# A change to a kernel

A Trainium2 kernel in raw Bass. Each change is traced through the code before it is run; then its result is given, and at the end why.

## The inputs

From the reference program:

~~~python
D_MODEL = 1024
BATCH = 1
SEQ = 256
DEPTH = 2
GRID_W = 64
CTX_LEN = 256
NORM_EPS = 1e-6
ROPE_THETA = 10000.0
Q_BLOCK = 128
GDN_HEADS = 8
GDN_DK = 64
GDN_DV = 64
GDN_CONV = 5
GDN_CHUNK = 64
GDN_QK_W = GDN_HEADS * GDN_DK
GDN_V_W = GDN_HEADS * GDN_DV
MLA_HEADS = 8
MLA_NOPE = 64
MLA_ROPE = 32
MLA_V = 64
MLA_Q_LORA = 256
MLA_KV_LORA = 128
NA_HEADS = 8
NA_DIM = 64
NA_WIN_H = 8
NA_WIN_W = 16
NA_W = NA_HEADS * NA_DIM
GQA_HEADS = 8
GQA_KV_HEADS = 2
GQA_DIM = 64
D_FF = -(-(8 * D_MODEL) // (3 * 256)) * 256
EVEN_SPLITS = (2 * GDN_QK_W + GDN_V_W, GDN_V_W, 2 * GDN_HEADS, 2 * GDN_HEADS, MLA_Q_LORA, MLA_KV_LORA, MLA_ROPE)
ODD_SPLITS = (NA_W, NA_W, NA_W, GQA_HEADS * GQA_DIM, GQA_KV_HEADS * GQA_DIM, GQA_KV_HEADS * GQA_DIM)
IN_EVEN = sum(EVEN_SPLITS)
IN_ODD = sum(ODD_SPLITS)
MIX_EVEN = GDN_V_W + MLA_HEADS * MLA_V
MIX_ODD = NA_W + GQA_HEADS * GQA_DIM
N_EVEN = (DEPTH + 1) // 2
N_ODD = DEPTH // 2
HEAD_DIM = 64
ATTN_WIDTH = D_MODEL // 2
KV_HEADS = 2
def setup_inputs(seed=0):
    out = dict(first_inputs(seed))
    for name, value in second_inputs(seed + 1).items():
        if name != "x":
            out[name + "_2"] = value
    return out
def setup_inputs(seed=0):
    import zlib
    import numpy as np
    out = dict(_drawn_inputs(seed))
    spreads = {}
    factors = {'mla_q_norm': 4.703,
     'mla_kv_norm': 2.98,
     'na_rpb': 12.351,
     'gqa_q_norm': 4.458,
     'gqa_k_norm': 4.477,
     'conv_ln_b_2': 4.665,
     'gdn_out_norm': 2.921}
    for name, (base, spread) in spreads.items():
        noise = np.random.default_rng([zlib.crc32(name.encode()), seed]).standard_normal(out[name].shape)
        drawn = base * np.exp(spread * noise) if base else spread * noise
        out[name] = jnp.asarray(drawn.astype(out[name].dtype))
    for name, factor in factors.items():
        out[name] = (out[name] * factor).astype(out[name].dtype)
    return out
~~~

## The kernel

This version passes the check below. Parts that the changes do not touch are left out, as marked.

~~~python
from contextlib import ExitStack
from dataclasses import dataclass
import concourse.bass as bass
from concourse import mybir
import numpy as np
F32 = mybir.dt.float32
I32 = mybir.dt.int32
ALU = mybir.AluOpType
ACT = mybir.ActivationFunctionType
AX = mybir.AxisListType.X
P = 128
D = 1024
KT = D // P
S = 256
# ... lines 15 to 21 left out
HEADS = 8
# ... lines 23 to 29 left out
def columns(width, start=0):
# ... lines 31 to 38 left out
def pack_tiles(w, tiles, rows=None):
# ... lines 40 to 134 left out
    same = (i // CHUNK) == (j // CHUNK)
# ... lines 136 to 144 left out
        for lv in range(6):
# ... lines 146 to 179 left out
    at, out = 0, {}
# ... lines 181 to 210 left out
        self.sem, self.n = sem, 0
    def reserve(self, k):
        b = self.n
        self.n += k
        return b
# ... lines 216 to 219 left out
class Plan:
    ENGINES = ("sync", "gpsimd", "scalar", "vector", "tensor")
    def __init__(self, nc, ctx, const_at, vector_at, n_blocks):
# ... lines 223 to 230 left out
        self.psum = ctx.enter_context(nc.psum_tensor("banks", [P, 8, 512], F32))
# ... lines 232 to 236 left out
    def sbuf(self, name, n, dt=F32):
        return self.ctx.enter_context(self.nc.sbuf_tensor(name, [P, n], dt))[:, :]
    def counter(self, name):
        if name not in self.counters:
            self.counters[name] = Counter(self.ctx.enter_context(self.nc.semaphore(name)))
        return self.counters[name]
    def c(self, name):
        at, n = self.const_at[name]
        return self.const[:, at:at + n]
    def v(self, name):
        at, n = self.vector_at[name]
        return self.vec[:, at:at + n]
    def bank(self, n, width=512):
        return self.psum[:, n, 0:width]
# ... lines 251 to 275 left out
def matmul_stage(K, n_m, n_k, rhs, T, evac, deps, who=None, k_ready=None, rows=None, banks=(0, 1, 2, 3), squares=False):
# ... lines 277 to 279 left out
    after = []
# ... lines 281 to 323 left out
    K.add(tensor=tensor, scalar=taker("scalar"), vector=sum_squares if squares else taker("vector"))
# ... lines 325 to 330 left out
def token_stage(K, n_k, width, lhs, n_t, evac, deps, banks=(0, 1, 2, 3)):
# ... lines 332 to 346 left out
    K.add(tensor=tensor, scalar=scalar)
# ... lines 348 to 351 left out
    sg = {c: K.counter(c) for c in counts}
    at = {c: sg[c].reserve(x) for c, x in counts.items()}
# ... lines 354 to 381 left out
    K.add(scalar=scalar, tensor=tensor, vector=vector)
# ... lines 383 to 405 left out
    K.add(scalar=scalar, tensor=tensor, vector=vector)
    return applied, ap, [(applied, ap + KT)]
def root_table(K):
    K.add(scalar=lambda act: act.activation(K.spare, K.c("eps"), ACT.Sqrt))
def modulated_norm(K, h, T, lo, gain, shift, out, deps, src_ready=None, beside=None, spread_bank=4):
    shifted = K.counter("shifted")
    b = shifted.reserve(KT)
    halves = range(lo // S, 2) if T == T2 or lo else range(2)
# ... lines 414 to 431 left out
    K.add(scalar=scalar)
    return (lambda k: [(shifted, b + k + 1)]), [(shifted, b + KT)]
def residual(K, h, T, lo, y, gain, deps):
    halves = range(lo // S, 2)
# ... lines 436 to 449 left out
class Modulation:
    def __init__(self, K, layer, n, silu, mod, product_bank, turned_bank, row=None, split=None, first_bank=None):
        self.K, self.layer, self.n, self.silu, self.mod = K, layer, n, silu, mod
        self.banks, self.split, self.first_bank = (product_bank, turned_bank), split or KT, first_bank
        self.sig = [K.counter(x) for x in ("mod_product", "mod_kept", "mod_turned", "mod_added")]
        self.at = [x.reserve(m) for x, m in zip(self.sig, (KT, 2 if split else 1, 1, 1))]
# ... lines 456 to 458 left out
        self.row = K.root[:, self.at[1] % 2, :] if row is None else row
    def reserve(self, lo, hi):
        for k in range(lo, hi):
            self.first.append(self.K.next_blocks(16, (self.sig[0], self.at[0] + k + 1)))
    def after(self, i):
        return [(self.sig[i], self.at[i] + (KT, 1 if self.split == KT else 2, 1, 1)[i])]
    def keep_first(self, act):
        act.wait_ge(self.sig[0].sem, self.at[0] + self.split)
        act.activation(self.row, self.K.bank(self.first_bank), ACT.Copy).then_inc(self.sig[1].sem, 1)
# ... lines 468 to 482 left out
    def keep(self, act):
# ... lines 484 to 486 left out
        act.activation(self.row, self.K.bank(self.banks[0]), ACT.Copy).then_inc(self.sig[1].sem, 1)
# ... lines 488 to 492 left out
    def add(self, dve):
        need(dve, self.after(2))
        bias = self.K.v("b_mod").rearrange("p (l n j m) -> p l n j m", l=2, n=3, j=4)[:, self.layer, self.n]
        two = self.K.bank(self.banks[1]).rearrange("p (m j c x) -> p j m c x", m=4, j=4, c=2)[:, :, :, :, 0]
        out = self.mod[:, self.layer, 16 * self.n:16 * self.n + 16, :].rearrange("p (j m) c -> p j m c", j=4)
        dve.tensor_tensor(out=out, in0=two, in1=bc(bias, 3, 2), op=ALU.add).then_inc(self.sig[3].sem, 1)
def first_norm(K, h, piece, gains, gain, shift, out, tokens_ready, rest_of_constants):
    counts = {"squared": KT, "summed": 1, "rooted": 1, "row_inverses": 1, "n_unit": KT, "n_gains": 1, "n_by_scalar": KT // 2, "n_by_vector": KT // 2}
    sg = {n: K.counter(n) for n in counts}
    at = {n: sg[n].reserve(c) for n, c in counts.items()}
    r = K.inverse[:, 0, :]
    halves = lambda k: [(out[:, k, hf * S:hf * S + S], gain(k, hf), shift(k, hf)) for hf in range(2)]
# ... lines 505 to 517 left out
        act.activation(r, K.bank(5), ACT.Sqrt, bias=K.c("eps"), scale=1.0 / D).then_inc(sg["rooted"].sem, 1)
# ... lines 519 to 541 left out
    K.add(tensor=tensor, scalar=scalar, vector=vector)
# ... lines 543 to 549 left out
    K.add(vector=vector)
# ... lines 551 to 559 left out
def attention_stage(K, rounds, outs, deps, buf, beside=None):
# ... lines 561 to 563 left out
    sg = {x: K.counter(x) for x in names}
    at = {x: sg[x].reserve(c) for x, c in names.items()}
# ... lines 566 to 579 left out
        ins = eng.tensor_copy(o, ps) if by[i] else eng.activation(o, ps, ACT.Copy)
# ... lines 581 to 633 left out
    def scalar(act):
# ... lines 635 to 641 left out
        for r in range(len(rounds) + 1):
# ... lines 643 to 647 left out
            if r and r % 4 == 0:
# ... lines 649 to 652 left out
                act.activation(spread, K.bank(7), ACT.Copy).then_inc(sg["inverses_kept"].sem, 1)
# ... lines 654 to 676 left out
    K.add(tensor=tensor, scalar=scalar, vector=vector)
    return [(sg["group_out"], at["group_out"] + len(outs))]
def rope_stage(K, items, rot, T, deps, tmp):
# ... lines 680 to 682 left out
    def tensor(pe):
        need(pe, deps)
        for i, (x, lo, hi, *_) in enumerate(items):
            if i >= 2:
                pe.wait_ge(done.sem, e + i - 1)
            pe.matmul(K.psum[lo:hi, 4 + i % 2, 0:T], rot[lo:hi, lo:hi], x, start=True, stop=True).then_inc(turned.sem, 1)
# ... lines 689 to 699 left out
    K.add(tensor=tensor, vector=vector)
    return [(done, e + n)]
class TokenProjection:
# ... lines 703 to 705 left out
    def __init__(self, K, x, n_k, token_sums, weight_sums, y, k_ready, groups, ahead=1, half=1, turned=(5, 6, 7, 3), junk=None, sets_free=(), banks=None, behind=None):
        self.K, self.n, self.k_ready, self.groups = K, n_k // 2, k_ready, groups
# ... lines 708 to 711 left out
        self.bank = {i: K.bank(b) for i, b in (banks or self.BANK).items()}
        n = self.n
        counts = {"f_weights": n, "f_tokens": len(groups), "f_products": n + 5, "f_first": 1, "f_quarters": 4}
        self.sg = {c: K.counter(c) for c in counts}
        self.at = {c: self.sg[c].reserve(x) for c, x in counts.items()}
# ... lines 717 to 732 left out
    def add_weights(self, dve, p, name="vector"):
        K, sg = self.K, self.sg
# ... lines 735 to 746 left out
        dve.tensor_tensor(out=t4, in0=b21, in1=t2, op=ALU.subtract).then_inc(sg["f_weights"].sem, 1)
    def add_tokens(self, dve, g, name="vector"):
# ... lines 749 to 756 left out
        dve.tensor_tensor(out=s4, in0=a12, in1=s2, op=ALU.subtract).then_inc(self.sg["f_tokens"].sem, 1)
    def tile(self, k):
        return self.K.bank(self.turned[k // 2])[:, k % 2 * S:k % 2 * S + S]
    def product(self, pe, p, i):
        K, n = self.K, self.n
# ... lines 762 to 775 left out
        return pe.matmul(self.bank[i], left, b, start=(p == 0), stop=(p == n - 1))
# ... lines 777 to 802 left out
                mm = pe.transpose(self.tile(k)[:, half * P:half * P + P], self.y[:, 2 * half + k // 4, k % 4 * P:k % 4 * P + P], self.K.c("ident"))
# ... lines 804 to 809 left out
    def take_first(self, act):
        need(act, [self.final(1)])
        act.activation(self.y[:, 0], self.bank[1], ACT.Copy).then_inc(self.sg["f_first"].sem, 1)
    def roots(self, act):
        sg, y = self.sg, self.y
        sums, partial, root = self.K.token_sum, self.K.token_partial, self.K.token_root[:, 0:2]
# ... lines 816 to 825 left out
    def scale_second(self, act):
        sg, y, inverse = self.sg, self.y, self.K.token_inverse[:, 0:2]
        need(act, [self.hit("row_inverses", 2)])
        act.activation(y[:, 1], y[:, 1], ACT.Copy, scale=inverse[:, 0:1]).then_inc(sg["taken_out_by_scalar"].sem, 1)
    def combine(self, dve):
        sg, y, bank = self.sg, self.y, self.bank
        sums, partial = self.K.token_sum, self.K.token_partial
# ... lines 833 to 850 left out
        sg, y = self.sg, self.y
# ... lines 852 to 877 left out
        K = self.K
        K.add(tensor=tensor, scalar=self.norm, vector=vector)
# ... lines 880 to 884 left out
class ContextKeys:
    def __init__(self, K, u, gk, gv):
        self.K, self.u, self.gk, self.gv = K, u, gk, gv
        self.made = K.counter("products")
        self.at = self.made.reserve(2)
# ... lines 890 to 908 left out
    def take_early(self, act):
        out = self.out
        act.wait_ge(self.made.sem, self.at + 1)
        act.activation(self.gk[:, 0, 0:S], self.K.bank(0, S), ACT.Copy).then_inc(out.sem, 1)
# ... lines 913 to 920 left out
    def late_keys(self):
        K = self.K
        made, out = K.counter("products"), K.counter("taken_out_by_scalar")
        m, o = made.reserve(1), out.reserve(1)
        def scalar(act):
            act.wait_ge(made.sem, m + 1)
            act.activation(self.gk[:, 0, S:], K.bank(7, S), ACT.Copy).then_inc(out.sem, 1)
        K.add(tensor=lambda pe: self.keys(pe, S, K.bank(7)).then_inc(made.sem, 1), scalar=scalar)
        return [(out, o + 1)]
    def late_values(self, banks_free):
        K = self.K
# ... lines 932 to 942 left out
        K.add(tensor=tensor, scalar=scalar)
# ... lines 944 to 946 left out
        self.K, self.piece, self.u = K, piece, R.u.rearrange("p (k n) -> p k n", k=KT)
# ... lines 948 to 951 left out
        banks = {1: 0, 2: 1, 3: 2, 4: 4, 5: 5, 6: 6, 7: 7}
# ... lines 953 to 965 left out
        K, a, b, u, piece = self.K, self.a, self.b, self.u, self.piece
        a.reserve_tail()
        counts = {"squared": KT, "summed": 1, "rooted": 1, "n_unit": KT, "shifted": KT}
        sg = {c: K.counter(c) for c in counts}
        at = {c: sg[c].reserve(x) for c, x in counts.items()}
# ... lines 971 to 1067 left out
        K.add(tensor=tensor, scalar=scalar, vector=vector)
# ... lines 1069 to 1072 left out
        self.K, self.wide, self.u = K, wide, R.u.rearrange("p (k n) -> p k n", k=KT)
# ... lines 1074 to 1090 left out
        K, a, b, u, n = self.K, self.a, self.b, self.u, self.a.n
        a.reserve_tail()
        counts = {"squared": KT, "summed": 1, "rooted": 1, "applied": KT, "shifted": KT}
        sg = {c: K.counter(c) for c in counts}
        at = {c: sg[c].reserve(x) for c, x in counts.items()}
# ... lines 1096 to 1098 left out
        banks = {1: [a.hit("f_first", 1)], 2: [a.hit("f_quarters", 1)], 3: [a.hit("f_quarters", 4)]}
# ... lines 1100 to 1154 left out
        K.add(tensor=tensor, scalar=scalar, vector=vector)
        return (lambda k: [hit("shifted", k + 1)]), *b.done()
class QuarterPairs:
    H = KT // 2
    def __init__(self, K, u, n_pairs, token_sums, sums, quarters, first_out):
        self.K, self.u, self.n, self.n_groups = K, u, n_pairs, n_pairs // 2
        self.t, self.s, self.z, self.p1 = token_sums, sums, quarters, first_out
        counts = {"f_weights": n_pairs, "f_tokens": 4, "f_products": n_pairs, "f_first": self.n_groups, "f_quarters": self.n_groups, "f_gate": self.n_groups, "f_hidden": self.n_groups}
        self.sg = {c: K.counter(c) for c in counts}
        self.at = {c: self.sg[c].reserve(x) for c, x in counts.items()}
# ... lines 1165 to 1177 left out
        before, last = self.hit("f_quarters", self.n_groups - 1), self.hit("f_quarters", self.n_groups)
# ... lines 1179 to 1181 left out
    def add_weights(self, dve, p):
        K = self.K
# ... lines 1184 to 1193 left out
        dve.tensor_tensor(out=s4, in0=a12, in1=s2, op=ALU.subtract).then_inc(self.sg["f_weights"].sem, 1)
# ... lines 1195 to 1198 left out
    def add_tokens(self, dve, k_ready):
# ... lines 1200 to 1202 left out
        dve.tensor_tensor(out=t3, in0=u[:, H:, P:2 * P], in1=u[:, 0:H, P:2 * P], op=ALU.subtract).then_inc(added.sem, 1)
        dve.tensor_tensor(out=t1, in0=u[:, 0:H, P:2 * P], in1=u[:, 0:H, 0:P], op=ALU.subtract).then_inc(added.sem, 1)
        need(dve, [self.hit("f_tokens", 2)])
        dve.tensor_tensor(out=t2, in0=u[:, H:, P:2 * P], in1=t1, op=ALU.subtract).then_inc(added.sem, 1)
        need(dve, [self.hit("f_tokens", 3)])
        dve.tensor_tensor(out=t4, in0=u[:, H:, 0:P], in1=t2, op=ALU.subtract).then_inc(added.sem, 1)
    def product(self, pe, p, i, k_ready=None):
        K, H = self.K, self.H
# ... lines 1211 to 1245 left out
    def take_first(self, act, g):
# ... lines 1247 to 1249 left out
        act.activation(self.p1, self.outs(g)[1], ACT.Copy).then_inc(self.sg["f_first"].sem, 1)
    def combine(self, dve, g):
# ... lines 1252 to 1258 left out
        step(dve.tensor_tensor(out=z[:, 1:4:2], in0=z[:, 4:6], in1=bc(o[5], 1, 2), op=ALU.add))
# ... lines 1260 to 1264 left out
    tiles = lambda g: hidden[:, 2 * g:2 * g + 2, :].rearrange("p f n -> p (f n)").rearrange("p (q n) -> p q n", q=4)
# ... lines 1266 to 1291 left out
    K.add(tensor=lambda pe: made.products(pe, k_ready), scalar=scalar, vector=vector)
# ... lines 1293 to 1297 left out
    tiles = lambda g: hidden[:, 4 * g:4 * g + 4, :].rearrange("p f n -> p (f n)")
# ... lines 1299 to 1320 left out
    K.add(tensor=lambda pe: made.products(pe, k_ready), scalar=scalar, vector=vector)
    return down, made.banks_free()
class WideFeedForward:
    H = KT // 2
    def __init__(self, K, u, n_f, hidden, token_sums, sums, quarters, first_out):
        self.K, self.u, self.n = K, u, n_f
# ... lines 1327 to 1339 left out
    def add_weights(self, dve, p):
# ... lines 1341 to 1348 left out
        dve.tensor_tensor(out=s3, in0=a11, in1=a21, op=ALU.subtract)
        step(dve.tensor_tensor(out=s1, in0=a21, in1=a22, op=ALU.add))
        step(dve.tensor_tensor(out=s2, in0=s1, in1=a11, op=ALU.subtract))
        dve.tensor_tensor(out=s4, in0=a12, in1=s2, op=ALU.subtract).then_inc(sg["f_weights"].sem, 1)
# ... lines 1353 to 1356 left out
    def run(self, k_ready, others_ready, second_half, meanwhile, down):
# ... lines 1358 to 1361 left out
        def tensor(pe):
            def product(p, i):
# ... lines 1364 to 1374 left out
                for k in range(H):
                    if p == 0 and i in (1, 2):
                        need(pe, k_ready(k if i == 1 else H + k))
                    elif p == 0 and i == 3:
# ... lines 1379 to 1400 left out
        def scalar(act):
            for p in range(n):
# ... lines 1403 to 1405 left out
                act.activation(self.p1, self.outs(p)[1], ACT.Copy).then_inc(sg["f_first"].sem, 1)
# ... lines 1407 to 1409 left out
        def vector(dve):
# ... lines 1411 to 1414 left out
            dve.tensor_tensor(out=t3, in0=u[:, H:, S:], in1=u[:, 0:H, S:], op=ALU.subtract).then_inc(sg["f_tokens"].sem, 1)
            dve.tensor_tensor(out=t1, in0=u[:, 0:H, S:], in1=u[:, 0:H, 0:S], op=ALU.subtract).then_inc(sg["f_tokens"].sem, 1)
            dve.wait_ge(sg["f_tokens"].sem, at["f_tokens"] + 2)
            dve.tensor_tensor(out=t2, in0=u[:, H:, S:], in1=t1, op=ALU.subtract).then_inc(sg["f_tokens"].sem, 1)
            dve.wait_ge(sg["f_tokens"].sem, at["f_tokens"] + 3)
            dve.tensor_tensor(out=t4, in0=u[:, H:, 0:S], in1=t2, op=ALU.subtract).then_inc(sg["f_tokens"].sem, 1)
            self.add_weights(dve, 1)
            meanwhile["vector"](dve)
            for p in range(n):
# ... lines 1424 to 1427 left out
                elif p:
                    dve.wait_ge(sg["f_hidden"].sem, at["f_hidden"] + p // 2)
                step(dve.tensor_tensor(out=z[:, 0:5:4], in0=bc(self.p1, 1, 2), in1=o["2,6"], op=ALU.add))
                step(dve.tensor_tensor(out=z[:, 5], in0=z[:, 4], in1=o[7], op=ALU.add))
                step(dve.tensor_tensor(out=z[:, 1:4:2], in0=z[:, 4:6], in1=bc(o[5], 1, 2), op=ALU.add))
# ... lines 1433 to 1457 left out
                return ap.rearrange(f"p ({' '.join(names)}) -> p {' '.join(names)}", **{x: y for x, y in zip(names, shape)})
        raise ValueError(f"no room for {shape}: {[(r[0].shape, r[1]) for r in self.regions]}")
def bc(ap, axis, n):
    ap = ap.unsqueeze(axis)
# ... lines 1462 to 1474 stand in the diff
    order = ((0, 1), (1, 0))
    halves = (slice(0, 64), slice(64, 128))
    level = K.c("levels").rearrange("p (l n) -> p l n", n=64)
    within = K.c("within").rearrange("p (d n) -> p d n", d=2)
    beyond = K.c("beyond").rearrange("p (d n) -> p d n", d=2)
    heads = lambda n: K.bank(n).rearrange("p (h n) -> p h n", n=64)
    nat = lambda m: m.rearrange("p (i q n) -> p q i n", i=4, q=2)
    state = lambda j, u, n: B["states"][u][(2 * j + n) % 3]
    tile = lambda j, u: pairs[j][u][1]
    cols = lambda j, u: slice(tile(j, u) * P, tile(j, u) * P + P)
    def at_head(m, h):
        return m[:, 4 * (h % 2) + h // 2, :]
    def coef(m):
        return bc(m.rearrange("p (q i) -> p q i", q=2), 3, 64)
    def tensor(pe):
        need(pe, deps)
        def grams(j):
            for g in range(2):
                t = tile(j, g) * P
                for p in range(2):
                    for x, right in enumerate((kT, qT)):
                        for i in range(4):
                            for n in range(2):
                                c = slice(t + 64 * n, t + 64 * n + 64)
                                o = K.psum[halves[n], 4 + 2 * g + p, 256 * x + 64 * i:256 * x + 64 * i + 64]
                                mm = pe.matmul(o, kT[halves[p], i, c], right[halves[p], i, c], start=True, stop=True)
                mm.then_inc(gram_made.sem, 1)
        def rows(j):
            for u in range(2):
                pe.wait_ge(sg["g_a"].sem, at["g_a"] + per["g_a"] * j + u + 1)
# ... lines 1505 to 1517 stand in the diff
            for u, (d, t) in enumerate(pairs[j]):
                for h in range(HEADS):
                    p, i = h % 2, h // 2
                    s = 4 * p + i
                    mm = pe.matmul(K.bank(4 + u)[halves[p], i * P:i * P + P], G["egc"][:, d, t, s:s + 1].to_broadcast([P, 64]), K.c("ident"), start=True, stop=True)
                mm.then_inc(sg["g_spread"].sem, 1)
        def levels(j):
            for lv in range(1, 6):
                for u in range(2):
# ... lines 1527 to 1535 stand in the diff
                elif lv == 3 and j == 1:
                    pe.wait_ge(sg["g_qd"].sem, at["g_qd"] + per["g_qd"] * j + 2)
                    grams(2)
                if lv == 4:
                    if j == 1:
                        pe.wait_ge(gram_out.sem, go + 4)
                    fills[j].product(pe, 0, 1)
                elif lv == 5:
                    fills[j].product(pe, 1, 3)
                for u in range(2):
# ... lines 1546 to 1560 stand in the diff
                pe.wait_ge(gram_out.sem, go + 4)
            for u in range(2):
                ke = C[u].rearrange("p h n -> p (h n)")
                pe.wait_ge(sg["g_keys"].sem, at["g_keys"] + per["g_keys"] * j + u + 1)
                pe.wait_ge(sg["g_y"].sem, at["g_y"] + per["g_y"] * j + 10 + u + 1)
# ... lines 1566 to 1577 stand in the diff
            pe.wait_ge(sg["g_uw_out"].sem, at["g_uw_out"] + per["g_uw_out"] * j + 2)
            for n in range(2):
                for u in range(2):
                    if n:
                        pe.wait_ge(sg["g_state"].sem, at["g_state"] + per["g_state"] * j + u + 1)
                    elif j:
                        pe.wait_ge(sg["g_state"].sem,
                                   at["g_state"] + per["g_state"] * (j - 1) + 2 + u + 1)
                    c, st = halves[order[u][n]], state(j, u, n)
                    for h in range(HEADS):
                        p, i = h % 2, h // 2
                        w = W[u][halves[p], i, 64 * order[u][n]:64 * order[u][n] + 64]
                        mm = pe.matmul(K.psum[c, 4 + p, 64 * i:64 * i + 64], w, st[halves[p], i, :], start=True, stop=True)
                    mm.then_inc(sg["g_vp"].sem, 1)
                if n == 0 and j + 1 < NP:
                    rows(j + 1)
                fills[j].product(pe, 4 + 2 * n, 5 + 2 * n)
                for u in range(2):
                    pe.wait_ge(sg["g_new"].sem, at["g_new"] + per["g_new"] * j + 2 * n + u + 1)
                    c = halves[order[u][n]]
                    for h in range(HEADS):
                        p, i = h % 2, h // 2
                        mm = pe.matmul(K.psum[halves[p], 2 * u, 64 * i:64 * i + 64], kd[u][c, 64 * h:64 * h + 64], U[u][c, 64 * h:64 * h + 64], start=True, stop=True)
                    mm.then_inc(sg["g_su"].sem, 1)
                fills[j].product(pe, 5 + 2 * n, 6 + 2 * n)
        def outputs(j):
            o = lambda u, n, p, i: K.psum[halves[p], 4 + 2 * u + n, 64 * i:64 * i + 64]
            for u in range(2):
# ... lines 1606 to 1608 left out
                for n in range(2):
                    for h in range(HEADS):
                        p, i = h % 2, h // 2
                        mm = pe.matmul(o(u, n, p, i), U[u][halves[n], 64 * h:64 * h + 64], at_head(QK[u], h)[halves[n]], start=(i == 0), stop=False, skip_group_check=True)
                mm.then_inc(sg["g_intra"].sem, 1)
            for u in range(2):
                pe.wait_ge(sg["g_intra"].sem, at["g_intra"] + per["g_intra"] * j + u + 1)
                for n in range(2):
                    st = state(j, u, order[u].index(n))
                    for h in range(HEADS):
                        p, i = h % 2, h // 2
                        mm = pe.matmul(o(u, n, p, i), st[halves[p], i, :], QD[u][halves[p], i, 64 * n:64 * n + 64], start=False, stop=True, skip_group_check=True)
                mm.then_inc(sg["g_o"].sem, 1)
        grams(0)
# ... lines 1623 to 1629 stand in the diff
            solve(j)
# ... lines 1631 to 1637 stand in the diff
            for g in range(2):
                act.wait_ge(gram_made.sem, gm + j + g + 1)
                for x in range(2):
                    ins = act.activation(B["gram"][tile(j, g) % 2][x].rearrange("p (q i) n -> p q (i n)", q=2), K.psum[:, 4 + 2 * g:6 + 2 * g, 256 * x:256 * x + 256], ACT.Copy)
                ins.then_inc(gram_out.sem, 1)
        def decays(j):
# ... lines 1644 to 1668 stand in the diff
            for u, (d, t) in enumerate(pairs[j]):
                if j:
                    pool.wait_ge(sg["g_qk"].sem, at["g_qk"] + per["g_qk"] * (j - 1) + u + 1)
                pool.tensor_tensor(out=E[u], in0=bc(within[:, d], 1, 8), in1=bc(G["g"][:, t, 8 * d:8 * d + 8], 2, 64), op=ALU.mult).then_inc(sg["g_a"].sem, 1)
        sources(0)
        for j in range(NP):
            for lv in range(6):
                for u, (d, t) in enumerate(pairs[j]):
                    if lv == 0:
                        pool.wait_ge(sg["g_c"].sem, at["g_c"] + per["g_c"] * j + u + 1)
# ... lines 1679 to 1694 stand in the diff
                            pool.wait_ge(sg["g_su"].sem,
                                         at["g_su"] + per["g_su"] * (j - 1) + 2 + u + 1)
                        pool.tensor_tensor(out=nat(kd[u]), in0=nat(ktok[:, t, :]), in1=coef(G["ekd"][:, d, t, :]), op=ALU.mult)
            for u, (d, t) in enumerate(pairs[j]):
                pool.wait_ge(sg["g_level"].sem, at["g_level"] + per["g_level"] * j + 10 + u + 1)
                ke = C[u].rearrange("p h n -> p (h n)")
                pool.tensor_tensor(out=nat(ke), in0=nat(ktok[:, t, :]), in1=coef(G["egc"][:, d, t, :]), op=ALU.mult).then_inc(sg["g_keys"].sem, 1)
            if j + 1 < NP:
                sources(j + 1)
    def vector(dve):
        step = K.in_turn(dve, "vector")
        need(dve, deps)
        ident = bc(K.c("ident64"), 1, 8)
        def exponents(j, u):
            d, t = pairs[j][u]
            dve.wait_ge(sg["g_rows"].sem, at["g_rows"] + per["g_rows"] * j + u + 1)
            step(dve.tensor_tensor(out=E[u], in0=heads(2 * u + 1), in1=bc(G["gcb"][:, d, t, :], 2, 64), op=ALU.subtract))
            dve.tensor_tensor(out=E[u], in0=E[u], in1=bc(beyond[:, d], 1, 8), op=ALU.add).then_inc(sg["g_e"].sem, 1)
        def coupling(j, u):
# ... lines 1714 to 1736 stand in the diff
                    if lv == 1:
                        dve.wait_ge(sg["g_spread"].sem,
                                    at["g_spread"] + per["g_spread"] * j + u + 1)
                        dve.tensor_tensor(out=QD[u].rearrange("p i n -> p (i n)"), in0=K.bank(4 + u), in1=qT[:, :, cols(j, u)], op=ALU.mult).then_inc(sg["g_qd"].sem, 1)
                    elif lv == 2:
                        dve.tensor_tensor(out=QK[u], in0=B["gram"][tile(j, u) % 2][1], in1=E[u], op=ALU.mult).then_inc(sg["g_qk"].sem, 1)
        def scan(j):
            for n in range(2):
                for u, (d, t) in enumerate(pairs[j]):
                    if n:
                        dve.wait_ge(sg["g_state"].sem, at["g_state"] + per["g_state"] * j + u + 1)
                    elif j:
                        dve.wait_ge(sg["g_state"].sem,
                                    at["g_state"] + per["g_state"] * (j - 1) + 2 + u + 1)
                    step(dve.tensor_tensor(out=state(j, u, n + 1), in0=state(j, u, n), in1=bc(G["gl"][:, order[u][n], 2 * t + d, :], 2, 64), op=ALU.mult))
                for u in range(2):
                    c = halves[order[u][n]]
                    dve.wait_ge(sg["g_vp"].sem, at["g_vp"] + per["g_vp"] * j + 2 * n + u + 1)
                    dve.tensor_tensor(out=nat(U[u][c]), in0=nat(U[u][c]), in1=K.psum[c, 4:6, 0:256].rearrange("p q (i n) -> p q i n", i=4), op=ALU.subtract).then_inc(sg["g_new"].sem, 1)
                if j + 1 < NP:
# ... lines 1757 to 1767 left out
            for u in range(2):
                dve.wait_ge(sg["g_o"].sem, at["g_o"] + per["g_o"] * j + u + 1)
                o = K.psum[:, 4 + 2 * u:6 + 2 * u, 0:256].rearrange("p n (i c) -> p i n c", i=4)
# ... lines 1771 to 1779 left out
        first_level(0)
        for j in range(NP):
            levels(j)
            scan(j)
            if j + 1 < NP:
                first_level(j + 1)
    K.add(tensor=tensor, scalar=scalar, vector=vector, gpsimd=gpsimd)
    return [(sg[n], at[n] + per[n] * NP) for n in ("g_o_out", "g_uw_out")] + fills[-1].after(3)
def even_projections(K, R, u, k_ready, qkvT, gate, qd, kvd, kpe, ktok, vtok, pads, conv, narrow, low_squares):
# ... lines 1789 to 1807 left out
    def tensor(pe):
# ... lines 1809 to 1822 left out
        def key_rows():
            pe.wait_ge(sg["e_narrow"].sem, at["e_narrow"] + 1)
            for t in range(4):
                mm = pe.matmul(K.psum[64:96, 6, t * P:t * P + P], narrow[:, t, :], K.c("ident"), start=True, stop=True)
            mm.then_inc(sg["e_spread"].sem, 1)
        def cumulate():
# ... lines 1829 to 1833 left out
            pe.matmul(sums[:, 64:128], K.c("halves"), flat, start=True, stop=True)
# ... lines 1835 to 1837 left out
        def unit_sum(i):
# ... lines 1839 to 1841 left out
            elif i == 3:
                pe.wait_ge(sg["e_factors"].sem, at["e_factors"] + 1)
                pe.wait_ge(sg["e_diff"].sem, at["e_diff"] + 1)
            elif i >= 4:
                pe.wait_ge(sg["e_root"].sem, at["e_root"] + i - 3)
            pe.matmul(sum_bank(i), K.c("halves"), K.square[:, i % 2], start=True, stop=True).then_inc(sg["e_sum"].sem, 1)
        def turn(i):
# ... lines 1849 to 1852 left out
            elif i == 4:
# ... lines 1854 to 1858 left out
            for m in range(4):
                t = i % 4
                mm = pe.transpose(turn_bank(i)[:, m * P:m * P + P], src[:, m, t * P:t * P + P], K.c("ident"))
# ... lines 1862 to 1867 left out
        for f in range(NF - 1):
# ... lines 1869 to 1871 left out
            elif f == 2:
# ... lines 1873 to 1884 left out
    def scalar(act):
        def take(f):
            act.wait_ge(sg["e_product"].sem, at["e_product"] + f + 1)
            ps = K.bank(f % 4)
            if f < 12:
                if f >= 2:
                    act.wait_ge(sg["e_conv"].sem, at["e_conv"] + f - 1)
                ins = act.activation(pads[f % 2][:, :, 2:2 + S], ps.rearrange("p (s n) -> p s n", s=2), ACT.Copy)
            elif f < 15:
                ins = act.activation(qd[:, f - 12, :] if f < 14 else kvd[:, 0, :], ps, ACT.Copy)
# ... lines 1895 to 1902 left out
        def turn_out(i):
            act.wait_ge(sg["e_turned"].sem, at["e_turned"] + i + 1)
            act.activation((vtok if i < 4 else ktok)[:, i % 4, :], turn_bank(i), ACT.Copy).then_inc(sg["e_turn_out"].sem, 1)
        act.wait_ge(sg["e_cleared"].sem, at["e_cleared"] + 1)
        act.wait_ge(sg["e_gates"].sem, at["e_gates"] + 1)
        act.activation(narrow, ab[:, :, 64:96], ACT.Copy).then_inc(sg["e_narrow"].sem, 1)
# ... lines 1909 to 1917 left out
        for f in range(NF - 1):
# ... lines 1919 to 1929 left out
            if f == 2:
                act.wait_ge(sg["e_spread"].sem, at["e_spread"] + 1)
                act.activation(kpe[64:96, :], K.psum[64:96, 6, :], ACT.Copy).then_inc(sg["e_key"].sem, 1)
            elif f == 4:
# ... lines 1934 to 1958 left out
    def vector(dve):
# ... lines 1960 to 1991 left out
        dve.tensor_tensor(out=x[:, :, 0:16], in0=ab[:, :, 0:16], in1=bc(R.rows[:, 16:32], 1, 4), op=ALU.add).then_inc(sg["e_shifted"].sem, 1)
# ... lines 1993 to 1996 left out
        dve.scalar_tensor_tensor(out=g, in0=soft[:, :, 0:16], scalar=-1.0, in1=bc(ea, 1, 4), op0=ALU.mult, op1=ALU.mult).then_inc(sg["e_decay"].sem, 1)
# ... lines 1998 to 2002 left out
        dve.tensor_tensor(out=diff, in0=diff, in1=strength, op=ALU.subtract).then_inc(sg["e_diff"].sem, 1)
# ... lines 2004 to 2032 left out
def output_norm(K, O, gate, deps):
# ... lines 2034 to 2038 left out
    def tensor(pe):
        for i in range(4):
            pe.wait_ge(squared.sem, sq + i + 1)
            pe.matmul(K.bank(4 + i), K.c("halves"), squares[i], start=True, stop=True).then_inc(summed.sem, 1)
# ... lines 2043 to 2060 left out
def even_mixer(K, R, u, k_ready, mod_pieces):
    T = T2
# ... lines 2063 to 2070 left out
    B = {"ktok": ya.get(4, 512), "vtok": ya.get(4, 512)}
# ... lines 2072 to 2119 left out
def latent_up(K, qd, kvd, kpe, q, k, values, tmp, deps, banks_free, normalise):
# ... lines 2121 to 2129 left out
    def tensor(pe):
# ... lines 2131 to 2138 left out
        for h in range(HEADS):
# ... lines 2140 to 2145 left out
            if h == 2:
                need(pe, banks_free)
                pe.matmul(K.psum[64:96, 4, 0:S], K.c("rot_mla")[64:96, 64:96], kpe[64:96, lat], start=True, stop=True).then_inc(sg["l_key_turned"].sem, 1)
# ... lines 2149 to 2160 left out
    def scalar(act):
        for h in range(HEADS):
            act.wait_ge(sg["l_products"].sem, at["l_products"] + h + 1)
            act.activation(q[0:96, h, :], K.psum[0:96, h % 4, :], ACT.Copy, scale=96 ** -0.5).then_inc(sg["l_taken"].sem, 1)
        for m in range(4):
            act.wait_ge(sg["l_products"].sem, at["l_products"] + HEADS + m + 1)
            act.activation(k[0:64, 2 * m, :], K.bank(m)[0:64], ACT.Copy)
            act.activation(k[0:64, 2 * m + 1, :], K.bank(m)[64:128], ACT.Copy).then_inc(sg["l_taken"].sem, 1)
        act.wait_ge(sg["l_products"].sem, at["l_products"] + 13)
        for t in range(4):
            act.activation(values[:, t], K.bank(t), ACT.Copy).then_inc(sg["l_taken"].sem, 1)
# ... lines 2172 to 2191 left out
    def gpsimd(pool):
        pool.wait_ge(sg["l_key"].sem, at["l_key"] + 1)
        pool.dma_start(k[64:96], bc(kpe[64:96, :], 1, HEADS)).then_inc(spread.sem, 16)
# ... lines 2195 to 2207 left out
def head_norms(K, gq, gk, scaled_gain, tmp, squares_made):
# ... lines 2209 to 2214 left out
    def sums(pe):
# ... lines 2216 to 2218 left out
        pe.matmul(K.bank(6), K.c("halves"), K.inverse[:, 1], start=True, stop=True).then_inc(sg["h_sums"].sem, 1)
# ... lines 2220 to 2291 left out
def bias_window(K, R, deps):
    done = K.counter("bias_ready")
    db = done.reserve(1)
    def vector(dve):
# ... lines 2296 to 2299 left out
        dve.tensor_tensor(out=flat, in0=flat, in1=bc(K.c("outside"), 1, 64), op=ALU.add).then_inc(done.sem, 1)
# ... lines 2301 to 2326 left out
def sparse_mixer(K, R, layer, u, deps, k_ready, ahead):
    area = Area(R.arena, R.y)
    q, kk, values, mask = area.get(4, S), area.get(1, S), area.get(2, P), area.get(2, S)
# ... lines 2330 to 2469 left out
    def scalar(act):
# ... lines 2471 to 2495 left out
        for m in range(len(tiles)):
# ... lines 2497 to 2518 left out
            elif m == 19:
                act.wait_ge(sg["in_meaned"].sem, at["in_meaned"] + 1)
                act.activation(z.rearrange("p m n -> p (m n)"), K.bank(5), ACT.Copy).then_inc(sg["in_pool"].sem, 1)
# ... lines 2522 to 2527 left out
    def vector(dve):
# ... lines 2529 to 2567 left out
        def normalise():
            dve.wait_ge(sg["in_root"].sem, at["in_root"] + 1)
            step(dve.reciprocal(K.inverse[:, 0, 0:S], K.root[:, 0, 0:S]))
            dve.tensor_tensor(out=xc, in0=xc, in1=bc(K.inverse[:, 0, 0:S], 1, 2), op=ALU.mult).then_inc(sg["in_normed"].sem, 1)
# ... lines 2572 to 2866 left out
~~~

## The check

Each version is built for the chip and then run in the instruction-level simulator with its race detector on. The run must end, and the outputs must be finite and agree with the reference within bounds. A version can fail by a data race, a semaphore race, a deadlock, NaN or inf, wrong values, a read of memory that it has not written, or a refusal by the build. The simulator fills memory that was never written with NaN and refuses most reads of bytes that still belong to an earlier tile. The race detector takes semaphore waits and drains, with what follows from them, as order. Queue order serves between TensorE's matmuls and transposes, except in the row-tile case below; on another engine it does not order a compute instruction's write after an earlier compute instruction's read, whatever the distance. It also counts as data races, when nothing orders them, two engines on one PSUM bank and 32-partition quadrant, reads included; two matmuls from different row tiles of one tiling mode into one bank and quadrant; and two Pool instructions in which different Q7 cores both read or both write the same 16 partitions, the cores being counted from each operand's start partition. A wait on an engine's compute instruction covers its earlier compute instructions. Most reads of SBUF or PSUM bytes last written under another tensor's name are refused, padding included.

## Change 1, to the kernel above

~~~diff
--- before.py
+++ after.py
@@ -1462,13 +1462,15 @@
     return ap.to_broadcast([n if i == axis else s for i, s in enumerate(ap.shape)])
 def delta_stage(K, B, G, pairs, fills, last_gate, deps):
     per = {"g_a": 2, "g_rows": 2, "g_e": 2, "g_exp": 2, "g_c": 2, "g_spread": 2, "g_qd": 2, "g_qk": 2,
-           "g_level": 12, "g_lv0": 2, "g_prod": 10, "g_prod_out": 10, "g_px": 8, "g_py": 10, "g_x": 10, "g_y": 12, "g_keys": 2,
+           "g_level": 12, "g_prod": 10, "g_prod_out": 10, "g_py": 10, "g_across": 10, "g_x": 10, "g_y": 12, "g_keys": 2,
            "g_uw": 2, "g_uw_out": 2, "g_vp": 4, "g_new": 4, "g_su": 4, "g_state": 4, "g_intra": 2, "g_o": 2, "g_o_out": 2}
     NP = len(pairs)
     sg = {n: K.counter(n) for n in per}
     at = {n: sg[n].reserve(c * NP) for n, c in per.items()}
     gram_made, gram_out = K.counter("g_gram"), K.counter("g_gram_out")
     gm, go = gram_made.reserve(4), gram_out.reserve(4)
+    moved = [K.counter(f"g_moved_{u}") for u in range(2)]
+    mv = [c.reserve(64 * NP) for c in moved]
     E, C, L, X, Y, PR = (B[n] for n in ("E", "C", "L", "X", "Y", "PR"))
     kd, QK, QD, U, W = (B[n] for n in ("kd", "QK", "QD", "U", "W"))
     qT, kT, ktok, vtok, O = B["qT"], B["kT"], B["ktok"], B["vtok"], B["O"]
@@ -1505,13 +1507,13 @@
                 for n in range(2):
                     mm = pe.matmul(heads(2 * u + 1)[halves[n]], K.c("ones")[halves[n], 0:64], E[u][halves[n]], start=True, stop=True)
                 mm.then_inc(sg["g_rows"].sem, 1)
-        def first_level(j):
+        def across(j, lv):
             for u in range(2):
-                pe.wait_ge(sg["g_level"].sem, at["g_level"] + per["g_level"] * j + u + 1)
-                for m in range(8):
-                    for n in range(2):
-                        mm = pe.matmul(heads(2 * u + 1)[halves[n], m, :], L[u][0][halves[n], m, :], K.c("ident")[halves[n], halves[n]], start=True, stop=True)
-                mm.then_inc(sg["g_lv0"].sem, 1)
+                pe.wait_ge(sg["g_y"].sem, at["g_y"] + per["g_y"] * j + 2 * lv + u + 1)
+                y = Y[u].rearrange("p h n -> p (h n)")
+                for i in range(4):
+                    mm = pe.transpose(K.bank(2 * u + 1)[:, i * P:i * P + P], y[:, i * P:i * P + P], K.c("ident"))
+                mm.then_inc(sg["g_across"].sem, 1)
         def spread(j):
             if j:
                 pe.wait_ge(sg["g_o_out"].sem, at["g_o_out"] + per["g_o_out"] * (j - 1) + 2)
@@ -1527,9 +1529,10 @@
                     pe.wait_ge(sg["g_level"].sem,
                                at["g_level"] + per["g_level"] * j + 2 * lv + u + 1)
                     pe.wait_ge(sg["g_x"].sem, at["g_x"] + per["g_x"] * j + 2 * (lv - 1) + u + 1)
-                    for m in range(8):
+                    for h in range(HEADS):
+                        p, i = h % 2, h // 2
                         for n in range(2):
-                            mm = pe.matmul(heads(2 * u)[halves[n], m, :], L[u][lv % 2][halves[n], m, :], X[u][halves[n], m, :], start=True, stop=True)
+                            mm = pe.matmul(K.psum[halves[n], 2 * u + p, 64 * i:64 * i + 64], L[u][lv % 2][halves[p], 4 * n + i, :], X[u][halves[p], 2 * i + n, :], start=True, stop=True)
                     mm.then_inc(sg["g_prod"].sem, 1)
                 if lv == 1:
                     spread(j)
@@ -1546,15 +1549,12 @@
                     pe.wait_ge(sg["g_prod_out"].sem,
                                at["g_prod_out"] + per["g_prod_out"] * j + 2 * (lv - 1) + u + 1)
                     pe.wait_ge(sg["g_y"].sem, at["g_y"] + per["g_y"] * j + 2 * (lv - 1) + u + 1)
-                    if lv < 5:
-                        for m in range(8):
-                            for n in range(2):
-                                mm = pe.matmul(heads(2 * u)[halves[n], m, :], Y[u][halves[n], m, :], PR[u][halves[n], m, :], start=True, stop=True)
-                        mm.then_inc(sg["g_px"].sem, 1)
-                    for m in range(8):
+                    for h in range(HEADS):
                         for n in range(2):
-                            mm = pe.matmul(heads(2 * u + 1)[halves[n], m, :], PR[u][halves[n], m, :], Y[u][halves[n], m, :], start=True, stop=True)
+                            mm = pe.matmul(heads(2 * u + 1)[halves[n], h, :], at_head(PR[u], h)[halves[n]], Y[u][halves[n], h, :], start=True, stop=True)
                     mm.then_inc(sg["g_py"].sem, 1)
+                if lv < 5:
+                    across(j, lv)
         def solve(j):
             pe.wait_ge(sg["g_qd"].sem, at["g_qd"] + per["g_qd"] * j + 2)
             if j == 1:
@@ -1566,12 +1566,12 @@
                 def turned(n):
                     for h in range(HEADS):
                         p, i = h % 2, h // 2
-                        mm = pe.matmul(K.psum[halves[p], (1, 4)[u] + n, 64 * i:64 * i + 64], ke[halves[n], 64 * h:64 * h + 64], at_head(Y[u], h)[halves[n]], start=True, stop=True)
+                        mm = pe.matmul(K.psum[halves[p], (1, 4)[u] + n, 64 * i:64 * i + 64], ke[halves[n], 64 * h:64 * h + 64], Y[u][:, h, :][halves[n]], start=True, stop=True)
                     return mm
                 turned(0)
                 for h in range(HEADS):
                     for n in range(2):
-                        pe.matmul(K.bank(3 * u)[halves[n], 64 * h:64 * h + 64], at_head(Y[u], h)[halves[n]], vtok[halves[n], tile(j, u), 64 * h:64 * h + 64], start=True, stop=True)
+                        pe.matmul(K.bank(3 * u)[halves[n], 64 * h:64 * h + 64], Y[u][:, h, :][halves[n]], vtok[halves[n], tile(j, u), 64 * h:64 * h + 64], start=True, stop=True)
                 turned(1).then_inc(sg["g_uw"].sem, 1)
             fills[j].product(pe, 3, 4)
         def scan(j):
@@ -1623,7 +1623,7 @@
         need(pe, last_gate["others_taken"])
         rows(0)
         last_gate["product"](pe)
-        first_level(0)
+        across(0, 0)
         need(pe, last_gate["taken"])
         for j in range(NP):
             levels(j)
@@ -1631,7 +1631,7 @@
             scan(j)
             outputs(j)
             if j + 1 < NP:
-                first_level(j + 1)
+                across(j + 1, 0)
     def scalar(act):
         need(act, deps)
         def grams(j):
@@ -1644,25 +1644,42 @@
             for u in range(2):
                 act.wait_ge(sg["g_e"].sem, at["g_e"] + per["g_e"] * j + u + 1)
                 act.activation(E[u], E[u], ACT.Exp).then_inc(sg["g_exp"].sem, 1)
+        def move(j):
+            for u in range(2):
+                act.wait_ge(sg["g_c"].sem, at["g_c"] + per["g_c"] * j + u + 1)
+                for p in range(2):
+                    for n in range(2):
+                        act.dma_start(C[u][halves[p], 4 * n:4 * n + 4, :], L[u][1][halves[n], 4 * p:4 * p + 4, :]).then_inc(moved[u].sem, 16)
+        def take_across(j, lv):
+            for u in range(2):
+                act.wait_ge(sg["g_across"].sem, at["g_across"] + per["g_across"] * j + 2 * lv + u + 1)
+                act.activation(X[u], heads(2 * u + 1), ACT.Copy).then_inc(sg["g_x"].sem, 1)
         grams(0)
         decays(0)
+        move(0)
         last_gate["take"](act)
+        take_across(0, 0)
         for j in range(NP):
             for lv in range(1, 6):
                 for u in range(2):
                     act.wait_ge(sg["g_prod"].sem,
                                 at["g_prod"] + per["g_prod"] * j + 2 * (lv - 1) + u + 1)
-                    act.activation(PR[u], heads(2 * u), ACT.Copy).then_inc(sg["g_prod_out"].sem, 1)
+                    act.activation(PR[u].rearrange("p (q i) n -> p q (i n)", q=2), K.psum[:, 2 * u:2 * u + 2, 0:256], ACT.Copy).then_inc(sg["g_prod_out"].sem, 1)
                 if lv == 3 and j == 1:
                     act.wait_ge(sg["g_qk"].sem, at["g_qk"] + per["g_qk"] * j + 2)
                     grams(2)
+                if lv < 5:
+                    take_across(j, lv)
             for u in range(2):
                 act.wait_ge(sg["g_uw"].sem, at["g_uw"] + per["g_uw"] * j + u + 1)
                 act.activation(U[u], K.bank(3 * u), ACT.Copy)
                 act.activation(W[u].rearrange("p i (n c) -> p n i c", n=2), K.psum[:, (1, 4)[u]:(3, 6)[u], 0:256].rearrange("p n (i c) -> p n i c", i=4), ACT.Copy).then_inc(sg["g_uw_out"].sem, 1)
             if j + 1 < NP:
                 decays(j + 1)
+                move(j + 1)
             fills[j].keep(act)
+            if j + 1 < NP:
+                take_across(j + 1, 0)
     def gpsimd(pool):
         need(pool, deps)
         def sources(j):
@@ -1679,16 +1696,20 @@
                         if j:
                             pool.wait_ge(sg["g_prod"].sem,
                                          at["g_prod"] + per["g_prod"] * (j - 1) + 6 + u + 1)
-                    elif lv == 1 and j:
-                        pool.wait_ge(sg["g_prod"].sem,
-                                     at["g_prod"] + per["g_prod"] * (j - 1) + 8 + u + 1)
+                    elif lv == 1:
+                        pool.wait_ge(moved[u].sem, mv[u] + 64 * (j + 1))
+                        pool.wait_ge(sg["g_level"].sem, at["g_level"] + per["g_level"] * j + u + 1)
                     elif lv == 2:
-                        pool.wait_ge(sg["g_lv0"].sem, at["g_lv0"] + per["g_lv0"] * j + u + 1)
                         pool.wait_ge(sg["g_y"].sem, at["g_y"] + per["g_y"] * j + u + 1)
                     elif lv > 2:
                         pool.wait_ge(sg["g_prod"].sem,
                                      at["g_prod"] + per["g_prod"] * j + 2 * (lv - 3) + u + 1)
-                    pool.tensor_tensor(out=L[u][lv % 2], in0=C[u], in1=bc(level[:, 6 * d + lv, :], 1, 8), op=ALU.mult).then_inc(sg["g_level"].sem, 1)
+                    mask = level[:, 6 * d + lv, :]
+                    if lv:
+                        ins = pool.tensor_tensor(out=L[u][lv % 2], in0=C[u], in1=bc(mask, 1, 8), op=ALU.mult)
+                    else:
+                        ins = pool.tensor_tensor(out=L[u][0].rearrange("p (i q) n -> p q i n", q=2), in0=L[u][1].rearrange("p (q i) n -> p q i n", q=2), in1=bc(bc(mask, 1, 4), 1, 2), op=ALU.mult)
+                    ins.then_inc(sg["g_level"].sem, 1)
                 if lv == 1:
                     for u, (d, t) in enumerate(pairs[j]):
                         if j:
@@ -1714,23 +1735,16 @@
             if j % 2 == 0:
                 dve.wait_ge(gram_out.sem, go + j + u + 1)
             if j:
-                dve.wait_ge(sg["g_uw"].sem, at["g_uw"] + per["g_uw"] * (j - 1) + u + 1)
+                dve.wait_ge(sg["g_prod"].sem, at["g_prod"] + per["g_prod"] * (j - 1) + 8 + u + 1)
             dve.wait_ge(sg["g_exp"].sem, at["g_exp"] + per["g_exp"] * j + u + 1)
-            dve.tensor_tensor(out=C[u], in0=B["gram"][tile(j, u) % 2][0], in1=E[u], op=ALU.mult).then_inc(sg["g_c"].sem, 1)
+            dve.tensor_tensor(out=L[u][1], in0=B["gram"][tile(j, u) % 2][0], in1=E[u], op=ALU.mult).then_inc(sg["g_c"].sem, 1)
         def first_level(j):
             for u in range(2):
                 dve.wait_ge(sg["g_level"].sem, at["g_level"] + per["g_level"] * j + u + 1)
                 dve.tensor_tensor(out=Y[u], in0=ident, in1=L[u][0], op=ALU.subtract).then_inc(sg["g_y"].sem, 1)
-            for u in range(2):
-                dve.wait_ge(sg["g_lv0"].sem, at["g_lv0"] + per["g_lv0"] * j + u + 1)
-                dve.tensor_tensor(out=X[u], in0=ident, in1=heads(2 * u + 1), op=ALU.subtract).then_inc(sg["g_x"].sem, 1)
         def levels(j):
             for lv in range(1, 6):
                 for u in range(2):
-                    if lv < 5:
-                        dve.wait_ge(sg["g_px"].sem,
-                                    at["g_px"] + per["g_px"] * j + 2 * (lv - 1) + u + 1)
-                        dve.tensor_tensor(out=X[u], in0=X[u], in1=heads(2 * u), op=ALU.subtract).then_inc(sg["g_x"].sem, 1)
                     dve.wait_ge(sg["g_py"].sem, at["g_py"] + per["g_py"] * j + 2 * (lv - 1) + u + 1)
                     dve.tensor_tensor(out=Y[u], in0=Y[u], in1=heads(2 * u + 1), op=ALU.subtract).then_inc(sg["g_y"].sem, 1)
                 for u in range(2):
~~~

### Trace

1. Hunks in order.
- Counters: `g_lv0` and `g_px` go; `g_across` (10 per j) and `moved[u]` (64 per j) come.
- TensorE `first_level` becomes `across`: four transposes of `Y[u]` into bank `2u+1`.
- `g_prod` matmuls: output now bank `2u+p`, partitions `halves[n]`, operands on `halves[p]`.
- `g_px` matmuls go; the `g_py` matmul uses `at_head(PR[u], h)` and `Y[u][halves[n], h]`; `across(j, lv)` follows for lv<5.
- `solve` reads `Y[u][:, h, :]`.
- The two `first_level` calls become `across(., 0)`.
- ScalarE gains `move` (DMA `L[u][1]` to `C[u]`) and `take_across` (bank `2u+1` to `X[u]`, increments `g_x`); the `PR` copy reads banks `2u:2u+2`.
- Pool: new waits at lv 1; the lv 0 product reads `L[u][1]`.
- VectorE: `coupling` writes `L[u][1]` and waits on `g_prod` instead of `g_uw`; the writes of `X` go.

2. Counts per j. `g_across`: `across` at lv 0 to 4, two each, 10. `g_x`: `take_across` at lv 0 to 4, 10. `moved[u]`: 4 DMAs of 16, 64; Pool waits for `64*(j+1)`, the full count. `g_y` stays 2+10=12. `across(j, lv)` waits for `2*lv+u+1`: 1, 2 at lv 0, and 9, 10 at lv 4, the matching `Y` updates. `g_prod` at lv waits for `g_x` `2*(lv-1)+u+1`, given by `take_across(j, lv-1)`. All agree with `per`.

3. Could `moved[u]` be met by mixed increments? `move(1)` follows `g_c` of j=1. That follows `g_prod` lv 5 of j=0, which follows Pool's `g_level` lv 5, issued after Pool's wait for 64. The batches cannot overlap.

4. Banks in one level, u=0. `take_across` reads bank 1; `g_prod` writes banks 0 and 1 after `g_x`. The `PR` copy reads both after `g_prod`. `g_py` writes bank 1 after `g_prod_out`. VectorE reads bank 1 after `g_py`, and `across` overwrites it after that `g_y`. For u=1 the same chain holds on banks 2 and 3. The next `g_prod` into bank 0 follows `g_prod_out` through the wait before `g_py`.

5. Row tiles. In `g_prod`, rows `halves[p]` go to bank `2u+p`, so each bank gets one row tile. In `g_py`, rows `halves[n]` write partitions `halves[n]`, so the two row tiles use different quadrants. Does `g_prod` p=1 (rows 64–127, bank 1, partitions 0–63) meet `g_py` n=0 (rows 0–63, same quadrants)? The chain `g_prod`, `g_prod_out` stands between them; back again, `g_py`, `g_y`, `g_across`, `g_x` does.

6. `across(j+1, 0)` into banks 1 and 3. `rows(j+1)` wrote those banks and `exponents(j+1, u)` read them on VectorE. `across` waits for `g_y` of VectorE's later `first_level(j+1)`, which covers those earlier reads. ScalarE's `U`/`W` reads of banks 1 to 3 precede through `g_uw_out` in `scan`. Which banks `fills` and `last_gate` use is left out.

7. Layout, by hand. `L[u][1][n, 4p+i]` holds the coupling of chunk n, head `2i+p`. `move` puts it at `C[halves[p], 4n+i]`, which `g_prod` reads as `L[halves[p], 4*n+i]`. Transposing `y[:, i*128:...]` (heads 2i, 2i+1) gives `X[halves[p], 2i+n]` = Y transposed for chunk n, head `2i+p`, matching `X[u][halves[p], 2*i+n]`. `PR` lands in order (p, i), matching `at_head`. The lv 0 product maps (q, i) to head `2i+q`. The update is Y − PRᵀY with PR = LᵀYᵀ, as before. The 64×64 mask is applied on the partition half of p rather than n; whether both halves of `levels` are equal is left out.

8. Reuse of `L[u][1]`. `coupling(j)` overwrites it after `g_prod` `(j-1)*10+8+u+1`, the lv 5 matmuls that last read it. Pool at lv 1 overwrites it after `moved` and after `g_level` `u+1`, its own lv 0 read. Both readers are covered.

9. Does `move(j+1)` overwrite `C[u]` while `solve(j)` still reads `ke`? The `g_uw` wait left `coupling`, but ScalarE waits for `g_uw` of j for both u just before `decays(j+1)` and `move(j+1)`. `g_uw` also follows `g_keys`, Pool's write of `ke`. `X[u]` is rewritten after `g_across`, a TensorE increment later than the `g_prod` matmuls that read it.

10. Removed waits. `g_lv0` guarded TensorE's read of `L[u][0]`, which no longer exists; VectorE's read stays covered by Pool's `g_y` wait at lv 2. The old lv 1 wait on `g_prod` now sits in `coupling` and reaches Pool through `g_c`.

11. Pool neighbours. The Trainium skill, GPSIMD Engine Reference, warns that consecutive Pool instructions are no barrier between cores. The new lv 0 product has all operands starting at partition 0 with 128 partitions, so each core keeps its own 16. The lv 0 write of `L[u][0]` follows `g_prod` lv 4 of j−1.

12. Cycles. ScalarE for j+1: `decays`, `move` (needs `g_c`), `fills[j].keep`, `take_across`. `g_c` needs `g_exp` from `decays`, issued earlier, plus `g_prod` of j. VectorE's placement of `coupling(j+1)` is left out; it needed `g_exp` before the change too. At the start `move(0)` precedes `last_gate["take"]`: `g_c` needs `rows(0)`, issued before `last_gate["product"]`. TensorE's `across(0,0)` needs `g_y`, from Pool lv 0 and `g_c`, none behind `take`. `grams(2)` on ScalarE waits for `g_qk` (VectorE lv 2) before `take_across(1, 3)`; VectorE reaches lv 2 without it.

13. Legality. The Trainium skill, DMA: Bandwidth & Descriptors, has ACT issuing plain copies through HWDGE. `move` is SBUF to SBUF, 64 partitions from dim 0, 256 contiguous elements each, incrementing by 16. The transposes take 128×128 from SBUF into PSUM; the dtypes of `B` are left out. The lv 0 operands have three free dims, all stepping within the partition. `C[u]` is fully written by four DMAs before Pool reads it at lv 1.

14. Weighing. No printed access lacks an order, the counts agree and the layouts match. The riskiest new access is the DMA write of `C[u]` in `move(j+1)` over `ke`, closed by ScalarE's `act.wait_ge(sg["g_uw"].sem, ...)` ahead of it. The open points are the unseen `fills` banks and the mask halves. The forecast is a pass.

Verdict before the run: it passes the check (chance of passing: 66 in 100).

### Result

The version passed the check.

## Why change 1 passed

A near version failed with a data race:

~~~text
PsumBankConflict: PSUM bank conflict (core 0): PE WRITE(banks) and the earlier PE WRITE(banks) both use PSUM bank 0, partitions 0-31, and nothing orders them: the earlier instruction is PE instruction #357 and engine PE is only synchronized with PE instructions through #352. PSUM collision: two Tensor Engine matmuls from different row tiles (stationary operands at SBUF partitions 0 and 64, tiling mode 64x64) write the same PSUM bank quadrant (partitions 0-63 and 0-63) without ordering. The PE array runs different row tiles of one tiling mode concurrently; on trn2 this is NRT error 1004 (PSUM_COLLISION) at 4 or more fp32 columns per matmul and silently wrong sums at 1-2 columns.
[cut]
~~~

From that version to this one:

~~~diff
--- before.py
+++ after.py
@@ -1533,5 +1533,5 @@
                         p, i = h % 2, h // 2
                         for n in range(2):
-                            mm = pe.matmul(heads(2 * u)[halves[n], h, :], L[u][lv % 2][halves[p], 4 * n + i, :], X[u][halves[p], 2 * i + n, :], start=True, stop=True)
+                            mm = pe.matmul(K.psum[halves[n], 2 * u + p, 64 * i:64 * i + 64], L[u][lv % 2][halves[p], 4 * n + i, :], X[u][halves[p], 2 * i + n, :], start=True, stop=True)
                     mm.then_inc(sg["g_prod"].sem, 1)
                 if lv == 1:
@@ -1550,7 +1550,7 @@
                                at["g_prod_out"] + per["g_prod_out"] * j + 2 * (lv - 1) + u + 1)
                     pe.wait_ge(sg["g_y"].sem, at["g_y"] + per["g_y"] * j + 2 * (lv - 1) + u + 1)
-                    for m in range(8):
+                    for h in range(HEADS):
                         for n in range(2):
-                            mm = pe.matmul(heads(2 * u + 1)[halves[n], m, :], PR[u][halves[n], m, :], Y[u][halves[n], m, :], start=True, stop=True)
+                            mm = pe.matmul(heads(2 * u + 1)[halves[n], h, :], at_head(PR[u], h)[halves[n]], Y[u][halves[n], h, :], start=True, stop=True)
                     mm.then_inc(sg["g_py"].sem, 1)
                 if lv < 5:
@@ -1665,5 +1665,5 @@
                     act.wait_ge(sg["g_prod"].sem,
                                 at["g_prod"] + per["g_prod"] * j + 2 * (lv - 1) + u + 1)
-                    act.activation(PR[u], heads(2 * u), ACT.Copy).then_inc(sg["g_prod_out"].sem, 1)
+                    act.activation(PR[u].rearrange("p (q i) n -> p q (i n)", q=2), K.psum[:, 2 * u:2 * u + 2, 0:256], ACT.Copy).then_inc(sg["g_prod_out"].sem, 1)
                 if lv == 3 and j == 1:
                     act.wait_ge(sg["g_qk"].sem, at["g_qk"] + per["g_qk"] * j + 2)
~~~

The weak place is the rewritten `g_prod` loop. Its operands now sit on `halves[p]` with `p = h % 2`, so consecutive heads come from different row tiles, at SBUF partitions 0 and 64, while the output partitions follow `halves[n]`. No semaphore wait stands between these matmuls.

The rule comes from the check and from the Trainium skill, PSUM — Partial Sum Buffer: two row tiles of one tiling mode may not write one bank and quadrant unordered. The near run's message states the same.

The near version wrote `heads(2 * u)[halves[n], h, :]`. For u=0, n=0, head 0 (rows at 0) and head 1 (rows at 64) both write bank 0, partitions 0-63. That is likely the pair in the message, which names bank 0 and stationary operands at partitions 0 and 64. Before the change, rows and output both followed `halves[n]`, so the two row tiles wrote different quadrants.

The passing line writes `K.psum[halves[n], 2 * u + p, 64 * i:64 * i + 64]`, one bank per row tile. The `PR` copy then gathers `K.psum[:, 2 * u:2 * u + 2, 0:256]` in (p, i) order, and `at_head` reads it so. The wait on `g_prod_out` keeps the `g_py` matmuls out of bank `2u+1` until that copy ends. The chip was not run.

The trace in hindsight. Step 5 decided it: bank `2u+p` gives each row tile of `g_prod` its own bank, the line whose absence made the near version fail. Steps 4 and 7 closed the reuse of bank `2u+1` and the `PR` order.

Steps 6, 7, 12 and 13 rested partly on left-out lines: the `fills` and `last_gate` banks, the halves of the `levels` mask, the placement of `coupling(j+1)`, the dtypes of `B`. The pass settles these for the simulator only. Step 14 ranked the `move` DMA over `ke` as riskiest; the one failure shown lies in the step 5 matmuls.

To carry over. When a change moves a matmul's operands to a different partition half than its output, list row tile, tiling mode, bank and output quadrant for each matmul, and check that no bank and quadrant receives two row tiles of one tiling mode unless a wait or a drain that covers the earlier matmul stands between them.
